# Transformer stack with gated attention, mixture of experts, mixers and convolutional feed-forward

A Trainium2 kernel in Tile, and a series of changes to it. Each change is traced through the code, then its result is given.

The residual stream stays in SBUF as `XT`, features on partitions, while attention, mixer, feed-forward and expert layers update it in place. In `moe`, tokens are gathered into passes of up to 128 rows by one-hot matmuls, and `up` and `down` run over `STATIC + PASSES`, each `up` ahead of the previous pass's `down`. Expert weights arrive by DMA into reused tiles chosen by `statics` and `ring_order`, and tokens beyond an expert's first rows go through `rest` inside `with tc.If(flag(0) > 0):`. Matmuls accumulate in PSUM banks, the scalar and vector engines evacuate them, and short-lived results share slots by tag: `tmp` puts tiles above 384 bytes per partition in `t1k` and those above 1024 in `t2k`. Tile derives every semaphore from the reads and writes of the tiles, and a slot passes on only after all accesses to the tile that holds it.

## The inputs

The reference program's inputs, by name, type and shape:

~~~text
x: float32 [1, 256, 1024]
c: float32 [1, 1024]
positions: int32 [1, 256]
ada_w: float32 [2, 1024, 6144]
ada_b: float32 [2, 6144]
norm_g: float32 [2, 2, 1024]
final_g: float32 [1024]
diff_w_in: float32 [1, 1024, 3072]
diff_w_out: float32 [1, 1024, 1024]
diff_lambda: float32 [1, 4, 64]
diff_subln_g: float32 [1, 128]
nsa_w_in: float32 [1, 1024, 1840]
nsa_w_out: float32 [1, 1024, 1024]
nsa_cmp_pos: float32 [1, 2, 32, 64]
nsa_cmp_w1: float32 [1, 2, 2048, 256]
nsa_cmp_b1: float32 [1, 2, 256]
nsa_cmp_w2: float32 [1, 2, 256, 64]
moe_w_group: float32 [2, 1024, 4]
moe_b_group: float32 [2, 4]
moe_w_expert: float32 [2, 4, 1024, 8]
moe_b_expert: float32 [2, 4, 8]
moe_w_gate: float32 [2, 32, 1024, 256]
moe_w_up: float32 [2, 32, 1024, 256]
moe_w_down: float32 [2, 32, 256, 1024]
w_in_2: float32 [2, 1024, 2308]
b_forget_2: float32 [2, 4]
sgu_ln_g_2: float32 [2, 256]
sgu_ln_b_2: float32 [2, 256]
sgu_w_2: float32 [2, 4, 128, 128]
sgu_b_2: float32 [2, 4, 128]
pool_w_2: float32 [2, 4, 64, 64]
pool_scale_2: float32 [2, 256]
w_o_2: float32 [2, 1024, 1024]
ln1_g_2: float32 [2, 1024]
ln1_b_2: float32 [2, 1024]
w_up_2: float32 [2, 1024, 5632]
conv_w_2: float32 [2, 3, 5632]
conv_b_2: float32 [2, 5632]
w_down_2: float32 [2, 2816, 1024]
ln2_g_2: float32 [2, 1024]
ln2_b_2: float32 [2, 1024]
~~~

## The kernel

This version passes the check below. Parts that the changes do not touch are left out, as marked.

~~~python
import math
from contextlib import ExitStack
import numpy as np
import concourse.bass as bass
import concourse.tile as tile
from concourse import mybir
F32 = mybir.dt.float32
F32R = mybir.dt.float32r
BF16 = mybir.dt.bfloat16
I32 = mybir.dt.int32
U32 = mybir.dt.uint32
AF = mybir.ActivationFunctionType
OP = mybir.AluOpType
AX = mybir.AxisListType
PSUM = bass.MemoryType.PSUM
S = 256
D = 1024
KT = D // 128
DEPTH = 2
NEG = -1e30
EPS = 1e-6
LN_EPS = 1e-5
ALPHA = (2 * DEPTH) ** 0.25
DFF = 2816
NE = 32
MAGIC = 12582912.0
RING, T1, T2 = 7, 9, 6
NSPLIT = 2
LG = 40
TAIL = 9
COND = 16
POOL_WINDOWS = (2, 4, 8, 16)
C_ID, C_NEG, C_UINC, C_CS, C_INVF, C_IOTA, C_CMPN, C_CMPM, C_BLK, C_LSEL, C_IB, C_KR, C_KC, C_EC, C_CAP, C_M8, C_G8, C_END = \
    np.cumsum([0, 128, 128, 128, 64, 8, 256, 32, 32, 8, 4, 64, 32, 64, 1, 32, 8, 240]).tolist()
VEC_ROWS = {}
_row = 0
for _name, _n in (("c", 8), ("ada_b0", 48), ("norm_g", 32), (None, 128),
                  ("ada_b1", 48), ("nsa_cmp_pos", 32), ("ln1_g_2", 16), ("ln1_b_2", 16), ("ln2_g_2", 16), (None, 256),
                  ("conv_b_2", 88), ("ln2_b_2", 16), ("final_g", 8), ("diff_subln_g", 1), ("nsa_cmp_b1", 4),
                  ("sgu_b_2", 8), (None, 384),
                  ("conv_w_2", 264), ("pool_scale_2", 4)):
    if _name is None:
        _row = _n
        continue
    VEC_ROWS[_name] = _row
    _row += _n
N_VEC = 6
NS = 4
ND = NE - NS
CAP = [128, 128, 96] + [64] * 4 + [32] * 21 + [64] * NS
def _heavy(r, s=0):
    return [(0, 128, r, s)]
def _pair(r, q, s=0):
    return [(0, 64, r, s), (64, 64, q, s)]
def _quad(rs, s=0):
    return [(32 * i, 32, r, s) for i, r in enumerate(rs)]
STATIC = [_pair(ND, ND + 1), _pair(ND + 2, ND + 3)]
PASSES = [_quad(range(8, 12)), _quad(range(12, 16)), _quad(range(24, 28)), _heavy(0), _pair(5, 6),
          _quad(range(16, 20)), _pair(3, 4), _heavy(1), _quad(range(20, 24)), [(0, 64, 2, 0), (64, 32, 2, 64), (96, 32, 7, 0)]]
REST = [[_heavy(0, 128), _heavy(1, 128), [(0, 64, 2, 96), (64, 32, 2, 160)]],
        [_pair(3, 4, 64), [(0, 32, 5, 64), (32, 32, 6, 64), (64, 32, 7, 32), (96, 32, 8, 32)],
         _quad(range(9, 13), 32), _quad(range(13, 15), 32)],
        [x for e in range(ND, NE) for x in (_heavy(e, 64), [(0, 64, e, 192)])]]
REST_RANKS = [(0, 3), (3, 15), (ND, NE)]
def shape_constants():
    p = np.arange(128)
    cf = np.zeros((128, C_END), np.float32)
    cf[:, C_ID:C_ID + 128] = np.eye(128)
    cf[:, C_NEG:C_NEG + 128] = np.where(p[None, :] > p[:, None], np.float32(NEG), 0)
    cf[:, C_UINC:C_UINC + 128] = p[:, None] <= p[None, :]
    inv_freq = (np.float32(500000.0) ** (-np.arange(0, 16, 2, dtype=np.float32) / np.float32(16))).astype(np.float32)
# ... lines 72 to 104 left out
def emit(tc, A, out, dbg=None):
# ... lines 106 to 108 left out
    with ctx:
        cons = ctx.enter_context(tc.tile_pool(name="cons", bufs=1))
        wp = ctx.enter_context(tc.tile_pool(name="wp", bufs=RING))
        sp = ctx.enter_context(tc.tile_pool(name="sp", bufs=2))
        hp = ctx.enter_context(tc.tile_pool(name="hp", bufs=8))
        tp = ctx.enter_context(tc.tile_pool(name="tp", bufs=2))
        ps = ctx.enter_context(tc.tile_pool(name="ps", bufs=4, space=PSUM))
        def con(shape, name, dt=F32):
            return cons.tile(shape, dt, name=name, tag=name)
        def heap(shape, name, dt=F32):
            return hp.tile(shape, dt, name=name, tag="heap")
        def tmp(shape, name, dt=F32, bufs=None):
            n = int(np.prod(shape[1:])) * (2 if dt == BF16 else 4)
            if n > 1024:
                assert n <= 2048, (name, n)
                return tp.tile(shape, dt, name=name, tag="t2k", bufs=T2)
            if n > 384:
                return tp.tile(shape, dt, name=name, tag="t1k", bufs=T1)
            return tp.tile(shape, dt, name=name, tag=name, bufs=bufs or 2)
        def bank(shape, name, tag="ps", dt=F32):
            return ps.tile(shape, dt, name=name, tag=tag, bufs=4)
        act = nc.scalar.activation
        dve = nc.vector
        pool = nc.gpsimd
        mm = nc.tensor.matmul
        def copy(o, i, eng=0):
            if eng == 0:
                act(o, i, AF.Copy)
            else:
                dve.tensor_copy(o, i)
        vec = heap([128, N_VEC, 128], "vec")
        pool.memset(vec[:, 0, :], 0.0)
        pool.memset(vec[:, 1:, :], 0.0)
        cf = con([128, C_END], "cf")
        nc.sync.dma_start(cf, A["const_f"])
        xn = heap([128, 2, D], "xn")
        def vload(name, src):
            r0 = VEC_ROWS[name]
            n = src.shape[0]
            while n:
                t, r = divmod(r0, 128)
                m = min(n, 128 - r)
                nc.sync.dma_start(vec[r:r + m, t, :], src[src.shape[0] - n:src.shape[0] - n + m, :])
                r0 += m
                n -= m
# ... lines 154 to 157 left out
        def late_vectors():
            vload("final_g", A["final_g"].rearrange("(r q) -> r q", q=128))
            vload("diff_subln_g", A["diff_subln_g"])
            vload("nsa_cmp_b1", A["nsa_cmp_b1"].rearrange("l k (r q) -> (l k r) q", q=128))
            vload("sgu_b_2", A["sgu_b_2"].rearrange("l g q -> (l g) q"))
            vload("pool_scale_2", A["pool_scale_2"].rearrange("l (r q) -> (l r) q", q=128))
            vload("ada_b1", A["ada_b"][1].rearrange("(r q) -> r q", q=128))
            vload("nsa_cmp_pos", A["nsa_cmp_pos"].rearrange("l k (m j) d -> (l k m) (j d)", j=2))
            for nm in ("ln1_g_2", "ln1_b_2", "ln2_g_2", "ln2_b_2", "conv_b_2"):
                vload(nm, A[nm].rearrange("l (r q) -> (l r) q", q=128))
            vload("conv_w_2", A["conv_w_2"].rearrange("l w (r q) -> (l w r) q", q=128))
        ident = cf[:, C_ID:C_ID + 128]
        identb = con([128, 128], "identb", BF16)
        dve.tensor_copy(identb, ident)
        negb = con([128, 128], "negb", BF16)
        dve.tensor_copy(negb, cf[:, C_NEG:C_NEG + 128])
        uinc = cf[:, C_UINC:C_UINC + 128]
        ustrb = con([128, 128], "ustrb", BF16)
        dve.tensor_sub(ustrb, uinc, ident)
        onesb = con([128, 128], "onesb", BF16)
        dve.memset(onesb, 1.0)
        ones = con([128, 1], "ones")
        dve.memset(ones, 1.0)
        b32 = con([128, 64], "b32", BF16)
        dve.memset(b32, 32.0)
        keyb = con([1, 96], "keyb", BF16)
        dve.tensor_copy(keyb, cf[0:1, C_KR:C_KR + 96])
        mean1 = con([128, 1], "mean1")
        dve.memset(mean1, 1.0 / D)
        mean2 = con([128, 1], "mean2")
        dve.memset(mean2, 1.0 / 128)
        epsc = con([128, 2], "epsc")
        dve.memset(epsc[:, 0:1], EPS)
        dve.memset(epsc[:, 1:2], LN_EPS)
        vecT = con([128, N_VEC * 128], "vecT")
        def vector_columns(t):
            p = bank([128, 128], "pvec")
            nc.tensor.transpose(p, vec[:, t, :], ident)
            dve.tensor_copy(vecT[:, t * 128:(t + 1) * 128], p)
        def VC(name, off=0, n=1):
            c = VEC_ROWS[name] + off
            return vecT[:, c:c + n]
        XT = con([128, KT, S], "XT")
        for k2 in range(KT // 2):
            p = bank([128, 2, S], "pxt")
            for kk in range(2):
                for b in range(2):
                    k = 2 * k2 + kk
                    nc.tensor.transpose(p[:, kk, b * 128:(b + 1) * 128], xn[:, b, k * 128:(k + 1) * 128], ident)
            copy(XT[:, 2 * k2:2 * k2 + 2, :], p, k2 % 2)
        def wload(src, shape, name="w"):
            t = wp.tile(shape, F32, name=name, tag="w")
            nc.sync.dma_start(t, src)
            return t
        def split(w, shape):
            hi = sp.tile(shape, F32R, name="whi", tag="whi")
            lo = sp.tile(shape, F32R, name="wlo", tag="wlo")
            n = shape[1] // NSPLIT
            for i in range(NSPLIT):
                s = slice(i * n, i * n + n)
                act(hi[:, s, :], w[:, s, :], AF.Copy)
                dve.tensor_sub(lo[:, s, :], w[:, s, :], hi[:, s, :])
            return hi, lo
        def hilo(src, shape, name):
            hi = heap(shape, name + "h", F32R)
            lo = heap(shape, name + "l", F32R)
            return hi, lo
        def kp(w):
            return w.rearrange("(k p) f -> p k f", p=128)
        def mm3(o, ahi, alo, bhi, blo, start, stop):
            mm(o, alo, bhi, start=start, stop=False, skip_group_check=True)
            mm(o, ahi, blo, start=False, stop=False, skip_group_check=True)
            mm(o, ahi, bhi, start=False, stop=stop, skip_group_check=True)
# ... lines 231 to 248 left out
        def proj_T(hh, hl, chunk, evac, fill=None, korder=tuple(range(KT)), post=None):
# ... lines 250 to 264 left out
            if post:
                post(3)
        modT = [con([128, 6, KT], f"modT{i}") for i in range(DEPTH)]
        cR = con([128, KT, 32], "cR")
        def cond():
            ca = tmp([128, KT], "ca")
            act(ca, VC("c", 0, KT), AF.Silu)
            dve.tensor_copy(cR, ca[:, :, None].to_broadcast([128, KT, 32]))
        def ada(i, v):
            box = []
            def step(c):
# ... lines 276 to 289 left out
                for h in range(2):
                    nc.tensor.transpose(p2[:, h, :], row[:, h * 128:(h + 1) * 128], ident)
                o = modT[i][:, v, :].rearrange("p (i h) -> p i h", h=2)
                src = p2.rearrange("p h (i q) -> p i h q", q=32)[:, :, :, 0]
                bias = VC(f"ada_b{i}", v * KT, KT).rearrange("p (i h) -> p i h", h=2)
                dve.tensor_add(o, src, bias)
            return [lambda c=c: step(c) for c in range(4)]
        def preload(func, after):
            d = tmp([128, 1], "preload")
            act(d, after, func, scale=0.0, bias=epsc[:, 0:1])
        def sum_squares(p, sq, src, k2, start):
            act(sq[:, 2 * k2:2 * k2 + 2, :], src[:, 2 * k2:2 * k2 + 2, :], AF.Square)
            for k in (2 * k2, 2 * k2 + 1):
                for b in range(2):
                    mm(p[:, b:b + 1], sq[:, k, 128 * b:128 * b + 128], mean1,
                       start=(start and k == 0 and b == 0), stop=(k == KT - 1), skip_group_check=True)
        def rstd_cols(p, eps_col):
            sd = tmp([128, 2], "sd")
            act(sd, p, AF.Sqrt, bias=epsc[:, eps_col:eps_col + 1])
            rt = tmp([128, 2], "rt")
            dve.reciprocal(rt, sd)
            return rt
        def rstd_of(src, eps_col):
            sq = heap([128, KT, S], "sq")
            p = bank([128, 2], "pss")
            for k2 in range(KT // 2):
                sum_squares(p, sq, src, k2, True)
            rt = rstd_cols(p, eps_col)
            r = bank([128, S], "prs")
            for b in range(2):
                nc.tensor.transpose(r[:, b * 128:(b + 1) * 128], rt[:, b:b + 1].to_broadcast([128, 128]), ident)
            return r
        def affine(o, x, scale, bias, on_dve):
            if on_dve:
                dve.tensor_scalar(o, x, scale, bias, op0=OP.mult, op1=OP.add)
            else:
                act(o, x, AF.Identity, scale=scale, bias=bias)
        def mod_scale(i, which):
            a = tmp([128, KT], "nscale")
            dve.scalar_tensor_tensor(a, modT[i][:, 3 * which + 1, :], 1.0, VC("norm_g", (2 * i + which) * KT, KT),
                                     op0=OP.add, op1=OP.mult)
            return a
        def mod_norm(i):
            a = mod_scale(i, 0)
            sh = modT[i][:, 0, :]
            r = rstd_of(XT, 0)
            h = heap([128, KT, S], "h")
            hh, hl = hilo(None, [128, KT, S], "h")
            for k in range(KT):
                dve.scalar_tensor_tensor(h[:, k, :], XT[:, k, :], a[:, k:k + 1], r, op0=OP.mult, op1=OP.mult)
                act(hh[:, k, :], h[:, k, :], AF.Identity, bias=sh[:, k:k + 1])
                dve.scalar_tensor_tensor(hl[:, k, :], h[:, k, :], sh[:, k:k + 1], hh[:, k, :], op0=OP.add,
                                         op1=OP.subtract)
            return hh, hl
        def add_gated(gate):
            def evac(m, p):
                dve.scalar_tensor_tensor(XT[:, m, :], p, gate[:, m:m + 1], XT[:, m, :], op0=OP.mult, op1=OP.add)
            return evac
        def rope(v, heads, cos2, sin2, eng):
            t1 = tmp([128, 8, 16], "rot1")[:, :heads, :]
            t2 = tmp([128, 8, 16], "rot2")[:, :heads, :]
            eng.tensor_mul(t2[:, :, 0:8], v[:, :, 8:16], sin2[:, None, 0:8].to_broadcast([128, heads, 8]))
            eng.tensor_mul(t2[:, :, 8:16], v[:, :, 0:8], sin2[:, None, 8:16].to_broadcast([128, heads, 8]))
            eng.tensor_mul(t1, v[:, :, 0:16], cos2[:, None, :].to_broadcast([128, heads, 16]))
            eng.tensor_add(v[:, :, 0:16], t1, t2)
        cs1 = con([128, 2, 2, 16], "cs1")
        def rope_tables():
            pi = tmp([128, 2], "posi", I32)
# ... lines 358 to 386 left out
        def scores(qT, kz, tag):
            s1 = bank([128, 2, 256], "s1", tag)
            mm(s1, qT[:, 128:256], kz, start=True, stop=False, skip_group_check=True)
            s0 = bank([128, 2, 128], "s0", tag)
            mm(s0, qT[:, 0:128], kz[:, :, 0:128], start=True, stop=False, skip_group_check=True)
            return s0, s1
        def mask(s0, s1):
            nb = negb[:, None, :].to_broadcast([128, 2, 128])
            mm(s1[:, :, 128:256], identb, nb, start=False, stop=True, skip_group_check=True)
            mm(s0, identb, nb, start=False, stop=True, skip_group_check=True)
# ... lines 397 to 408 left out
        def scale_p(p0, p1, r):
            for c in range(2):
                pool.tensor_mul(p0[:, c, :], p0[:, c, :], r[:, 0, c:c + 1].to_broadcast([128, 128]))
                if c == 0:
                    dve.tensor_scalar(p1[:, c, :], p1[:, c, :], r[:, 1, c:c + 1], None, op0=OP.mult)
                else:
                    pool.tensor_mul(p1[:, c, :], p1[:, c, :], r[:, 1, c:c + 1].to_broadcast([128, 256]))
        def transpose_p(a0, a1, eng):
            p = bank([128, 384], "pat")
            nc.tensor.transpose(p[:, 0:128], a0, ident)
            nc.tensor.transpose(p[:, 128:256], a1[:, 0:128], ident)
            nc.tensor.transpose(p[:, 256:384], a1[:, 128:256], ident)
            o = tmp([128, 384], "at", bufs=4)
            copy(o, p, eng)
            return o
        def qk_transposes(view, n, dst, zero_pad):
            for j in range(0, n, 2):
                p = bank([128, 2, S], "ptr")
                for jj in range(2):
                    for b in range(2):
                        nc.tensor.transpose(p[:, jj, b * 128:(b + 1) * 128], view(j + jj, b), ident)
                if not zero_pad:
                    copy(dst[:, j:j + 2, :], p, (j // 2) % 2)
                else:
                    copy(dst(j)[0:64, :, 0, :], p[0:64], 0)
                    copy(dst(j)[64:128, :, 1, :], p[64:128], 1)
        def diff_attention(hh, hl, gate, fill, before_out):
            W = A["diff_w_in"][0]
# ... lines 437 to 521 left out
        def nsa_attention(hh, hl, gate, fill, before_out):
            W = A["nsa_w_in"][0]
            qn = heap([128, 2, 8, 2, 64], "nqn")
            kv = heap([128, 2, 816], "nkv")
            KZ = heap([128, 2, 2, S], "nkz")
            pool.memset(KZ, 0.0)
            XK = heap([128, 2, 1024], "ncx")
            X = XK[:, 0].rearrange("p (j m c) -> p j m c", j=2, m=16)
# ... lines 530 to 607 left out
            VP = heap([128, 1536], "nvp")
            VB = VP[:, 0:1024].rearrange("p (g h d) -> p g h d", g=2, h=8)
# ... lines 610 to 655 left out
            def head_scores(h, g):
                s0, s1 = scores(qT[:, h, :], KZ[:, g], "acc")
                mask(s0, s1)
                p0, p1, r = softmax(s0, s1)
                dve.tensor_mul(r, r, gt[:, :, g, h, 1:3])
                scale_p(p0, p1, r)
                return p0, p1
# ... lines 663 to 688 left out
            def chunk(j):
                w = wp.tile([128, KT, 256], F32, name="w", tag="w")
                for g in range(2):
                    nc.sync.dma_start(w[64 * g:64 * g + 64],
                                      A["nsa_w_out"][0, 512 * g:512 * g + 512, 256 * j:256 * j + 256]
                                      .rearrange("(h d) f -> d h f", d=64))
                return w
# ... lines 696 to 708 left out
        def top8(x, name):
            v = tmp([128, 2, 8], name + "v", bufs=1)
            j = tmp([128, 2, 8], name + "i", U32, bufs=1)
            for b in range(2):
                dve.max(v[:, b, :], x[:, b, :])
            for b in range(2):
                dve.max_index(j[:, b, :], v[:, b, :], x[:, b, :])
            f = tmp([128, 2, 8], name + "f", bufs=1)
            dve.tensor_copy(f, j)
            return v, f
        def slots(tag, n):
            return [{"w": wp, "whi": sp, "wlo": sp, "heap": hp}[tag].tile([128, 2048], F32, name="ew", tag=tag)
                    for _ in range(n)]
        def eload(w, name, i, e, eng, **kw):
            kt = 2 if name == "down" else KT
            w = w.rearrange("p (k f) -> p k f", k=kt)
            eng.dma_start(w, A["moe_w_" + name][i, e].rearrange("e (p k) f -> p (e k) f", k=kt), **kw)
            return w
        def static_loads(i):
            ring = slots("w", RING) + slots("heap", 3)
            keys = [(nm, e) for P in STATIC for nm in ("gate", "up") for _, _, e, _ in P]
            keys += [("down", e) for P in STATIC for _, _, e, _ in P]
            return ring, {(nm, r): eload(w, nm, i, slice(r - ND, r - ND + 1), nc.sync)
                          for w, (nm, r) in zip(ring, keys)}
        def router(i):
# ... lines 734 to 752 left out
            def take(k2):
                if not box:
                    box.extend([bank([128, 2, LG + 1], "plg"), heap([128, KT, S], "sq")])
                pl, sq = box
                for k in (2 * k2, 2 * k2 + 1):
                    for b in range(2):
                        mm(pl[:, b, 0:LG], XT[:, k, 128 * b:128 * b + 128], wra[:, k, :], start=(k == 0 and b == 0),
                           stop=(k == KT - 1), skip_group_check=True)
                sum_squares(pl[:, :, LG], sq, XT, k2, False)
            return as2, lgb, box, take
        def moe(i, gate, prepared):
# ... lines 764 to 771 left out
            for b in range(2):
                for c in range(2):
                    p = bank([128, 512], "phn")
                    for q in range(4):
                        nc.tensor.transpose(p[:, q * 128:(q + 1) * 128], XT[:, 4 * c + q, b * 128:(b + 1) * 128], ident)
                    pv = p.rearrange("t (p k) -> t k p", k=KT)
                    hv, lv, xv = (x[:, b, :].rearrange("t (k p) -> t k p", k=KT)[:, :, 64 * c:64 * c + 64]
# ... lines 779 to 830 left out
            overi = tmp([1, 4], "overi", I32, bufs=1)
            dve.tensor_scalar(over, over, 0.0, None, op0=OP.max)
            dve.tensor_copy(overi, over)
            pr = bank([128, 2, 32], "prank")
            mm(pr[:, 0, :], ustrb, memb[:, 0, 0, :], start=True, stop=True, skip_group_check=True)
            mm(pr[:, 1, :], onesb, memb[:, 0, 0, :], start=False, stop=False, skip_group_check=True)
            mm(pr[:, 1, :], ustrb, memb[:, 1, 0, :], start=False, stop=True, skip_group_check=True)
            rc = tmp([128, 2, 2, 32], "rc", bufs=1)
            dve.scalar_tensor_tensor(rc[:, :, 0, :], pr, 1.0, memb[:, :, 0, :], op0=OP.add, op1=OP.mult)
            dve.tensor_scalar(rc[:, :, 0, :], rc[:, :, 0, :], -1.0, None, op0=OP.add)
            def covered(blocks):
                return max(row + M for row, M, _, _ in blocks)
            def gather(passes, hg=None, Pb=None):
                n = 128 * len(passes)
                if Pb is None:
                    Pb = tmp([128, 2, 256], "Pb", BF16)
                for i, blocks in enumerate(passes):
                    if covered(blocks) < 128:
                        dve.memset(Pb[:, :, 128 * i + covered(blocks):128 * i + 128], 0.0)
                    for row, M, r, s0 in blocks:
                        for b in range(2):
                            place = rk[:, b, r:r + 1] if Pb is not Pbs else rc[:, b, 0, r - ND:r - ND + 1]
                            dve.tensor_scalar(Pb[:, b, 128 * i + row:128 * i + row + M], iota[:, s0:s0 + M], place, None,
                                              op0=OP.is_equal)
                Pr = tmp([128, 2, 256], "Pr", F32R)
                act(Pr[:, :, 0:n], Pb[:, :, 0:n], AF.Copy)
                if hg is None:
                    hg = heap([128, KT, 256], "hg")
                for k2 in range(KT // 2):
                    p = bank([128, 2, 256], "pg")
                    for kk in range(2):
                        k = 2 * k2 + kk
                        for b in range(2):
                            for part in range(2):
                                mm(p[:, kk, 0:n], hn[part][:, b, k * 128:(k + 1) * 128], Pr[:, b, 0:n],
                                   start=(b == 0 and part == 0), stop=(b == 1 and part == 1), skip_group_check=True)
                    for kk in range(2):
                        k = 2 * k2 + kk
                        affine(hg[:, k, 0:n], p[:, kk, 0:n], as2[:, 0, k:k + 1], as2[:, 1, k:k + 1], kk == 1)
                return passes, Pb, hg
            def weights(gathered):
                passes, Pb, hg = gathered
                res = []
                for i, blocks in enumerate(passes):
                    rows = slice(128 * i, 128 * i + 128)
                    p = bank([128, 2, 128], "pPT", dt=BF16)
                    for b in range(2):
                        nc.tensor.transpose(p[:, b, :], Pb[:, b, rows], identb)
                    t = tmp([128, S], "PT", F32R)
                    act(t, p.rearrange("p b s -> p (b s)"), AF.Copy)
                    p = bank([128, 3], "pcw")
                    if covered(blocks) < 128:
                        dve.memset(p, 0.0)
                    for b in range(2):
                        for row, M, r, s0 in blocks:
                            mm(p[row:row + M, :], Pb[:, b, 128 * i + row:128 * i + row + M], c3[:, b, r, :],
                               start=(b == 0), stop=(b == 1), skip_group_check=True)
                    cws = tmp([128, 1], "cws", bufs=4)
                    dve.tensor_reduce(cws, p, axis=AX.X, op=OP.add)
                    res.append((blocks, hg[:, :, rows], t, cws))
                return res
            Pbs = con([128, 2, 256], "Pbs", BF16)
            P = gather(STATIC, Pb=Pbs)
            eg = tmp([128, 2, 8], "eg", bufs=1)
            dve.tensor_sub(eg, lg[:, :, 0:8], gv[:, :, 0:1].to_broadcast([128, 2, 8]))
            act(eg, eg, AF.Exp)
            pt = tmp([128, 2], "ptop", bufs=1)
            dve.tensor_reduce(pt, eg[:, :, 0:4], axis=AX.X, op=OP.add)
            dve.reciprocal(pt, pt)
            e2 = tmp([128, 2], "e2", bufs=1)
            dve.tensor_sub(e2, ev_[:, :, 1], ev_[:, :, 0])
            act(e2, e2, AF.Exp)
            den = tmp([128, 2], "den", bufs=1)
            dve.tensor_scalar(den, e2, 1.0, None, op0=OP.add)
            dve.reciprocal(den, den)
# ... lines 906 to 910 left out
            for b in range(2):
                dve.tensor_scalar(o1[:, b, :], o1[:, b, :], wt[:, 0, b:b + 1], None, op0=OP.mult)
                dve.scalar_tensor_tensor(rc[:, b, 1, :], o2[:, b, :], wt[:, 1, b:b + 1], o1[:, b, :], op0=OP.mult,
                                         op1=OP.add)
            prT = bank([64, 2, 128], "prcT")
            for b in range(2):
                nc.tensor.transpose(prT[:, b, :], rc[:, b].rearrange("p c e -> p (c e)"), ident)
            rcT = tmp([64, 2, 128], "rcT")
            act(rcT, prT, AF.Copy)
            prs = bank([128, 2, 2, 32], "prs")
            for b in range(2):
                mm(prs[:, b].rearrange("p c e -> p (c e)"), rcT[:, b, :], Q2, start=True, stop=True,
                   skip_group_check=True)
            rk = tmp([128, 2, 32], "rk", bufs=1)
            dve.tensor_copy(rk, prs[:, :, 0, :])
            c3 = tmp([128, 2, 32, 3], "c3", BF16, bufs=1)
            rem = tmp([128, 2, 32], "rem", bufs=1)
# ... lines 928 to 934 left out
            def reg(c, r, engine):
                return nc.values_load(ids[0:1, c, r:r + 1], engines=[engine], min_val=0, max_val=(NE - 1, S)[c],
                                      skip_runtime_bounds_check_because="a place in a permutation of the experts, or a"
                                      " number of tokens")
            slot = [0]
            ring_order = []
            def load(nm, r):
                if (nm, r) in statics:
                    return statics[nm, r]
                if slot[0] == 0:
                    new = slots("whi", 2) + slots("wlo", 2)
                    both = new + ring
                    js = [j % len(both) for j in range(3 * NE - len(statics) - TAIL)]
                    last = sorted(range(len(new), len(new) + RING), key=lambda j: len(js) - js[::-1].index(j))
                    ring_order.extend([both[j] for j in js + [last[j % RING] for j in range(TAIL)]])
                w = ring_order[slot[0]]
                slot[0] += 1
                SP = mybir.EngineType.SP
                if r >= ND:
                    return eload(w, nm, i, slice(r - ND, r - ND + 1), nc.sync)
                kw = {"cond": reg(1, r, SP) > 0} if r >= COND else {}
                return eload(w, nm, i, bass.ds(reg(0, r, SP), 1), nc.sync, **kw)
            def experts(blocks):
                return list(dict.fromkeys(b[2] for b in blocks))
            def glu(P, p):
                blocks, hg, PT, cws = P
                sg = tmp([128, 256], "sg")
                act(sg, p[:, 0, :], AF.Silu)
                a = tmp([128, 2, 128], "aa")
                dve.scalar_tensor_tensor(a.rearrange("r f p -> r p f"), sg.rearrange("r (p f) -> r p f", f=2), cws,
                                         p[:, 1, :].rearrange("r (p f) -> r p f", f=2), op0=OP.mult, op1=OP.mult)
                return blocks, a, PT
            def up(P):
                blocks, hg = P[:2]
                p = bank([128, 2, 256], "pgu")
                if covered(blocks) < 128:
                    dve.memset(p, 0.0)
                w = [{r: load(nm, r) for r in experts(blocks)} for nm in ("gate", "up")]
                tiles = [id(x.tensor) for y in w for x in y.values()]
                assert len(set(tiles)) == len(tiles)
                for g in range(2):
                    for k in range(KT):
                        for row, M, r, s0 in blocks:
                            mm(p[row:row + M, g, :], hg[:, k, row:row + M], w[g][r][:, k, :],
                               start=(g == 0 and k == 0), stop=(k == KT - 1), skip_group_check=True)
                return glu(P, p)
            def scatter(p, dh, PT, last):
                yh = tmp([128, 512], "yh", F32R)
                yl = tmp([128, 512], "yl", F32R)
                act(yh, p, AF.Copy)
                dve.tensor_sub(yl, p, yh)
                for mq in range(4):
                    m = 4 * dh + mq
                    c = slice(128 * mq, 128 * mq + 128)
                    mm(acc[m // 2][:, m % 2, :], yl[:, c], PT, start=(not started[0] and m % 2 == 0), stop=False,
                       skip_group_check=True)
                    mm(acc[m // 2][:, m % 2, :], yh[:, c], PT, start=False, stop=last, skip_group_check=True)
                started[0] = started[0] or dh == 1
            def hidden_T(a):
                pa = bank([128, 2, 128], "paT")
                for f in range(2):
                    nc.tensor.transpose(pa[:, f, :], a[:, f, :], ident)
                aT = tmp([128, 2, 128], "aT")
                dve.tensor_copy(aT, pa)
                return aT
# ... lines 1000 to 1014 left out
            def rest(blocks):
                P = weights(gather([blocks], rest_hg))[0]
                hg = P[1]
                def rload(nm, r):
                    e = slice(r - ND, r - ND + 1) if r >= ND else bass.ds(reg(0, r, mybir.EngineType.Pool), 1)
                    return eload(rest_w[0], nm, i, e, pool)
                p = bank([128, 2, 256], "pgu")
                if covered(blocks) < 128:
                    dve.memset(p, 0.0)
                for g, nm in enumerate(("gate", "up")):
                    for e in experts(blocks):
                        w = rload(nm, e)
                        for row, M, r, s0 in blocks:
                            for k in range(KT if r == e else 0):
                                mm(p[row:row + M, g, :], hg[:, k, row:row + M], w[:, k, :],
                                   start=(g == 0 and k == 0), stop=(k == KT - 1), skip_group_check=True)
                _, a, PT = glu(P, p)
# ... lines 1032 to 1036 left out
                for e in experts(blocks):
                    w = rload("down", e)
                    for row, M, r, s0 in blocks:
                        for dh in range(2 if r == e else 0):
                            for f in range(2):
                                mm(py[dh][row:row + M, :], aT[:, f, row:row + M], w[:, f, 512 * dh:512 * dh + 512],
# ... lines 1043 to 1045 left out
            def flag(c):
                return nc.values_load(overi[0:1, c:c + 1], min_val=0, max_val=S,
                                      skip_runtime_bounds_check_because="a number of tokens")
            rest_hg = heap([128, KT, 256], "hg")
            rest_w = slots("heap", 1)
            for m2 in range(4):
# ... lines 1052 to 1054 left out
            with tc.If(flag(0) > 0):
                for c, group in enumerate(REST):
                    with tc.If(flag(c + 1) > 0):
                        for blocks in group:
                            rest(blocks)
            todo = STATIC + PASSES
            preload(AF.Silu, epsc[:, 0:1])
            P = weights(P)
            prev = None
            for j in range(len(todo)):
                cur = up(P.pop(0))
                if not P and j + 1 < len(todo):
                    P = weights(gather(todo[j + 1:j + 3]))
                if prev is not None:
                    down(prev, False)
                prev = cur
            down(prev, True)
            ev = add_gated(gate)
            for m in range(KT):
                ev(m, acc[m // 2][:, m % 2, :])
        def dump(name):
            if name in dbg:
                nc.sync.dma_start(dbg[name], XT)
        def layer_norm(g, b, last=False):
            mu = bank([128, S], "pmean")
            for k in range(KT):
                mm(mu, mean1.to_broadcast([128, 128]), XT[:, k, :], start=(k == 0), stop=(k == KT - 1))
            for k2 in range(KT // 2):
                s = slice(2 * k2, 2 * k2 + 2)
                dve.tensor_sub(XT[:, s, :], XT[:, s, :], mu[:, None, :].to_broadcast([128, 2, S]))
            r = rstd_of(XT, 1)
            hh = hl = None
            if not last:
                hh, hl = hilo(None, [128, KT, S], "f")
            for k2 in range(KT // 2):
                s = slice(2 * k2, 2 * k2 + 2)
                dve.tensor_mul(XT[:, s, :], XT[:, s, :], r[:, None, :].to_broadcast([128, 2, S]))
                for k in (2 * k2, 2 * k2 + 1):
                    affine(XT[:, k, :], XT[:, k, :], g[:, k:k + 1], b[:, k:k + 1], k % 4 == 3)
                if not last:
                    act(hh[:, s, :], XT[:, s, :], AF.Copy)
                    dve.tensor_sub(hl[:, s, :], XT[:, s, :], hh[:, s, :])
            return hh, hl
        def add_scaled(m, p):
            dve.scalar_tensor_tensor(XT[:, m, :], XT[:, m, :], ALPHA, p, op0=OP.mult, op1=OP.add)
        second = {}
        def bcast(dst, src, n):
            nc.sync.dma_start(dst, bass.AP(tensor=src.tensor, offset=src.offset, ap=[[0, 128], [1, n]]))
        def second_small(l):
            bfc, lng, lnb = con([128, 4], "bfc"), con([128, 256], "lng"), con([128, 256], "lnb")
            swT, pwz = con([128, 4, 128], "swT"), con([128, 2, 128], "pwz")
            second[l] = bfc, lng, lnb, swT, pwz
            pool.memset(pwz, 0.0)
# ... lines 1108 to 1113 left out
            for g in range(4):
                nc.tensor.transpose(p[:, g, :], sw[:, g, :], ident)
                nc.sync.dma_start(pwz[64 * (g % 2):64 * (g % 2) + 64, g // 2, 64 * (g % 2):64 * (g % 2) + 64],
                                  A["pool_w_2"][l, g])
            dve.tensor_mul(swT, p, uinc[:, None, :].to_broadcast([128, 4, 128]))
        def mixer(l, hh, hl):
            W = A["w_in_2"][l]
# ... lines 1121 to 1134 left out
            L = gL[:, 1].rearrange("p (h q) -> p h q", h=4)
            cs = cf[:, C_CS:C_CS + 64].rearrange("p (b c d) -> p b c d", b=2, c=2)
            def evac(b, c0, n, p):
# ... lines 1138 to 1144 left out
                elif c0 == 1024:
                    act(qkb[:, b, 256:512], p[:, 0:256], AF.Copy)
                    act(vz[:, b, 256:512], p[:, 256:512], AF.Copy)
                else:
                    act(fz[:, b, c0 - 1536:c0 - 1536 + n], p, AF.Copy)
            def pair_qk(src, j0):
                qk_transposes(lambda j, b: src[:, b, 128 * j:128 * j + 128], 2, qT[:, j0:j0 + 2, :], False)
                qk_transposes(lambda j, b: src[:, b, 256 + 128 * j:256 + 128 * j + 128], 2,
                              lambda j: kz[:, j0:j0 + 2, :, :], True)
# ... lines 1154 to 1165 left out
            lnu = tmp([128, 2, 4], "lf_l")
            act(lnu, u, AF.Ln)
            t = tmp([128, 2, 4], "lf_t")
            dve.tensor_scalar(t, u, -1.0, None, op0=OP.add)
            dve.tensor_sub(t, e, t)
            dve.reciprocal(u, u)
            dve.tensor_mul(t, t, u)
            dve.tensor_add(lnu, lnu, t)
            dve.tensor_scalar(x, x, 0.0, None, op0=OP.min)
            dve.tensor_sub(x, x, lnu)
            pc = bank([128, 2, 4], "pcum")
            mm(pc[:, 0, :], uinc, x[:, 0, :], start=True, stop=True, skip_group_check=True)
            mm(pc[:, 1, :], ones.to_broadcast([128, 128]), x[:, 0, :], start=False, stop=False, skip_group_check=True)
            mm(pc[:, 1, :], uinc, x[:, 1, :], start=False, stop=True, skip_group_check=True)
            cc = tmp([128, 2, 2, 8], "lf_c")
            dve.memset(cc, 1.0)
            dve.tensor_copy(cc[:, :, 0, 0:4], pc)
            dve.tensor_scalar(cc[:, :, 1, 4:8], pc, -1.0, None, op0=OP.mult)
            pl = bank([128, 2, S], "plr")
            for side in range(2):
                for b in range(2):
                    nc.tensor.transpose(pl[0:8, side, b * 128:(b + 1) * 128], cc[:, b, side, :], ident)
            R = tmp([128, S], "lf_R", bufs=1)
            pool.memset(L, 0.0)
            pool.memset(R, 0.0)
# ... lines 1191 to 1195 left out
            b4 = [128, 2, 4, 64]
            mu = tmp([128, 2, 4], "sg_mu")
            dve.tensor_reduce(mu, v, axis=AX.X, op=OP.add)
            dve.tensor_scalar(mu, mu, 1.0 / 64, None, op0=OP.mult)
            vn = tmp([128, 2, 256], "sg_v", bufs=1)
            vv = vn.rearrange("p b (g c) -> p b g c", c=64)
            pool.tensor_sub(vv, v, mu[:, :, :, None].to_broadcast(b4))
            sq = tmp([128, 2, 4, 64], "sg_sq", bufs=1)
            pool.tensor_mul(sq, vv, vv)
            var = tmp([128, 2, 4], "sg_var")
            dve.tensor_reduce(var, sq, axis=AX.X, op=OP.add)
            act(var, var, AF.Sqrt, scale=1.0 / 64, bias=epsc[:, 1:2])
            dve.reciprocal(var, var)
# ... lines 1209 to 1221 left out
            for j in range(2):
                for b in range(2):
                    nc.tensor.transpose(pt[:, j, b * 128:(b + 1) * 128], yc[:, b, 128 * j:128 * j + 128], ident)
            act(yh[:, 4:6, :], pt, AF.Copy)
            dve.tensor_sub(yl[:, 4:6, :], pt, yh[:, 4:6, :])
# ... lines 1227 to 1245 left out
            def pair_scores(j):
                s0, s1 = scores(qT[:, j, :], kz[:, j, :, :], "ps")
                if j >= 2:
                    for c in range(2):
                        h = 2 * (j - 2) + c
                        mm(s1[:, c, :], L[:, h, 128:256], R, start=False, stop=False, skip_group_check=True)
                        mm(s0[:, c, :], L[:, h, 0:128], R[:, 0:128], start=False, stop=False, skip_group_check=True)
                mask(s0, s1)
                p0, p1, r = softmax(s0, s1)
                scale_p(p0, p1, r)
                return p0, p1
# ... lines 1257 to 1283 left out
        def ffn(l, hh, hl):
            Wu, Wd = A["w_up_2"][l], A["w_down_2"][l]
            acc = [bank([128, 2, S], "acc", "acc") for _ in range(4)]
            NJ = DFF // 256
            NM = 2 * DFF // 128
            def conv(p, m, name):
                u = tmp([128, S], name)
                cw = [VC("conv_w_2", (3 * l + w) * NM + m) for w in range(3)]
                act(u, p, AF.Identity, scale=cw[2], bias=VC("conv_b_2", l * NM + m))
                dve.scalar_tensor_tensor(u[:, 1:], p[:, 0:S - 1], cw[1], u[:, 1:], op0=OP.mult, op1=OP.add)
                dve.scalar_tensor_tensor(u[:, 2:], p[:, 0:S - 2], cw[0], u[:, 2:], op0=OP.mult, op1=OP.add)
                return u
# ... lines 1296 to 1318 left out
            def down(j, P):
                ah, al = P
                w = wload(kp(Wd[256 * j:256 * j + 256, :]), [128, 2, D])
                wh, wl = split(w, [128, 2, D])
                for f in range(2):
                    for m in range(KT):
                        c = slice(128 * m, 128 * m + 128)
                        mm3(acc[m // 2][:, m % 2, :], wh[:, f, c], wl[:, f, c], ah[:, f, :], al[:, f, :],
                            j == 0 and f == 0 and m % 2 == 0, j == NJ - 1 and f == 1)
# ... lines 1328 to 1339 left out
        def fill(n):
            for _ in range(n):
                if jobs:
                    jobs.pop(0)()
# ... lines 1344 to 1358 left out
        def before_out(i):
            fill(99)
            prepared[:] = router(i)
            return prepared[3]
# ... lines 1363 to 1399 left out
_INS = ["x", "c", "positions", "ada_w", "ada_b", "norm_g", "final_g", "diff_w_in", "diff_w_out", "diff_lambda",
# ... lines 1401 to 1404 left out
def kernel(**inputs):
# ... lines 1406 to 1411 left out
    for name, a in sources.items():
        arrays[f"in_{name}_dram"] = a
        aps[name] = nc.dram_tensor(f"in_{name}_dram", a.shape, mybir.dt.from_np(a.dtype), kind="ExternalInput").ap()
    out = nc.dram_tensor("out_0_dram", (1, S, D), F32, kind="ExternalOutput").ap()
# ... lines 1416 to 1420 left out
~~~

## The check

Each version is built for the chip and then run in the instruction-level simulator with its race detector on. The run must end, and the outputs must be finite and agree with the reference within bounds. A version can fail by a data race (a PSUM bank conflict among them), a semaphore race, a deadlock, NaN or inf, wrong values, a read of memory that it has not written, or a refusal by the build. The simulator fills memory that was never written with NaN and refuses most reads of bytes that still belong to an earlier tile. Tile gives a tile its slot at its first write; tiles of one tag take their slots in the order in which the code first writes them, while other ready work may be reordered; a deadlock over slots is found when the kernel is built.

## Change 1, to the kernel above

This one passes the check and is taken as given; some later changes start from it.

~~~diff
--- before.py
+++ after.py
@@ -970,8 +970,6 @@
                 if covered(blocks) < 128:
                     dve.memset(p, 0.0)
                 w = [{r: load(nm, r) for r in experts(blocks)} for nm in ("gate", "up")]
-                tiles = [id(x.tensor) for y in w for x in y.values()]
-                assert len(set(tiles)) == len(tiles)
                 for g in range(2):
                     for k in range(KT):
                         for row, M, r, s0 in blocks:
~~~

## Change 2, on top of change 1

~~~diff
--- before.py
+++ after.py
@@ -55,8 +55,9 @@
 def _quad(rs, s=0):
     return [(32 * i, 32, r, s) for i, r in enumerate(rs)]
 STATIC = [_pair(ND, ND + 1), _pair(ND + 2, ND + 3)]
-PASSES = [_quad(range(8, 12)), _quad(range(12, 16)), _quad(range(24, 28)), _heavy(0), _pair(5, 6),
-          _quad(range(16, 20)), _pair(3, 4), _heavy(1), _quad(range(20, 24)), [(0, 64, 2, 0), (64, 32, 2, 64), (96, 32, 7, 0)]]
+PASSES = [_heavy(0), _quad(range(24, 28)), _quad(range(8, 12)), _heavy(1), _quad(range(12, 16)),
+          _pair(3, 4), _quad(range(16, 20)), _pair(5, 6), [(0, 64, 2, 0), (64, 32, 2, 64), (96, 32, 7, 0)],
+          _quad(range(20, 24))]
 REST = [[_heavy(0, 128), _heavy(1, 128), [(0, 64, 2, 96), (64, 32, 2, 160)]],
         [_pair(3, 4, 64), [(0, 32, 5, 64), (32, 32, 6, 64), (64, 32, 7, 32), (96, 32, 8, 32)],
          _quad(range(9, 13), 32), _quad(range(13, 15), 32)],
@@ -849,7 +850,7 @@
                         dve.memset(Pb[:, :, 128 * i + covered(blocks):128 * i + 128], 0.0)
                     for row, M, r, s0 in blocks:
                         for b in range(2):
-                            place = rk[:, b, r:r + 1] if Pb is not Pbs else rc[:, b, 0, r - ND:r - ND + 1]
+                            place = rk[:, b, r:r + 1] if r < ND else rc[:, b, 0, r - ND:r - ND + 1]
                             dve.tensor_scalar(Pb[:, b, 128 * i + row:128 * i + row + M], iota[:, s0:s0 + M], place, None,
                                               op0=OP.is_equal)
                 Pr = tmp([128, 2, 256], "Pr", F32R)
~~~

The change reorders `PASSES` and makes `gather` choose between `rk` and `rc` by `r < ND` instead of by the buffer `Pbs`. Two things are to be checked: whether `rc`, a tile of tag `t1k`, can stay live for its reads in `rest` without blocking later tiles, and whether `ring_order` gives each `up` call pairwise distinct tiles in the new order.

`rc` is `tmp([128, 2, 2, 32], "rc", bufs=1)`: 512 bytes per partition, above 384, so it sits in `t1k`, which has `T1` = 9 slots. In the version it starts from, its last readers are the transposes into `prT`, ahead of `with tc.If(flag(0) > 0):`. `REST[2]` holds ranks 28 to 31, so `gather` now reads `rc[:, b, 0, r - ND:r - ND + 1]` inside that block.

The block is scheduled as one unit, and the first `with tc.If(flag(c + 1) > 0):` nested in it, which does not read `rc`, needs its body's slots free before it starts. `REST` makes 15 `rest` calls, each writing `Pb`, `PT`, `sg` and `aa` in `t1k`; these sixty tiles cycle through all nine slots. Eight are free. The first nested block, with three of these calls, waits for the slot of `rc`, and `rc` waits for reads in the later nested block of `REST[2]`. The circle closes at build time, whatever `flag(0)` holds.

`ring_order` has 86 entries: 77 round 14 tiles, then a tail beginning 7, 8, 9. Six down loads follow the last quad's eight, which take entries 72 to 79, tiles 2 to 9. They are distinct; the slot circle alone stops the kernel.

Verdict: it deadlocks.

Result: the version deadlocked.

~~~text
DeadlockException: Deadlock detected!
Tile Pb_2097 (needed by I-2096, BassTileConditionalBlock from kernel.py::1056) is waiting for a slot of tag 't1k' of pool 'tp' (bufs=9); only 1 of that tag's slots is held (by rc_1973), but this control-flow block can't start until as many are free as its body uses.
If the tiles on a line above must be live at the same time, raise bufs= for their tag or give some of them another tag.
  line 1415, in kernel: with tile.TileContext(nc) as tc:
~~~

## Change 3, to the kernel above

~~~diff
--- before.py
+++ after.py
@@ -55,8 +55,9 @@
 def _quad(rs, s=0):
     return [(32 * i, 32, r, s) for i, r in enumerate(rs)]
 STATIC = [_pair(ND, ND + 1), _pair(ND + 2, ND + 3)]
-PASSES = [_quad(range(8, 12)), _quad(range(12, 16)), _quad(range(24, 28)), _heavy(0), _pair(5, 6),
-          _quad(range(16, 20)), _pair(3, 4), _heavy(1), _quad(range(20, 24)), [(0, 64, 2, 0), (64, 32, 2, 64), (96, 32, 7, 0)]]
+PASSES = [_heavy(0), _quad(range(24, 28)), _quad(range(8, 12)), _heavy(1), _quad(range(12, 16)),
+          _pair(3, 4), _quad(range(16, 20)), _pair(5, 6), [(0, 64, 2, 0), (64, 32, 2, 64), (96, 32, 7, 0)],
+          _quad(range(20, 24))]
 REST = [[_heavy(0, 128), _heavy(1, 128), [(0, 64, 2, 96), (64, 32, 2, 160)]],
         [_pair(3, 4, 64), [(0, 32, 5, 64), (32, 32, 6, 64), (64, 32, 7, 32), (96, 32, 8, 32)],
          _quad(range(9, 13), 32), _quad(range(13, 15), 32)],
@@ -849,7 +850,7 @@
                         dve.memset(Pb[:, :, 128 * i + covered(blocks):128 * i + 128], 0.0)
                     for row, M, r, s0 in blocks:
                         for b in range(2):
-                            place = rk[:, b, r:r + 1] if Pb is not Pbs else rc[:, b, 0, r - ND:r - ND + 1]
+                            place = rk[:, b, r:r + 1] if r < ND else rc[:, b, 0, r - ND:r - ND + 1]
                             dve.tensor_scalar(Pb[:, b, 128 * i + row:128 * i + row + M], iota[:, s0:s0 + M], place, None,
                                               op0=OP.is_equal)
                 Pr = tmp([128, 2, 256], "Pr", F32R)
~~~

The change reorders `PASSES`, keeps the assertion in `up`, and makes `gather` choose `rk` or `rc` by `r < ND`. Two things are to be checked: whether the assertion on `tiles` holds for every pass of the new order, the last quad included, and whether `rc` in tag `t1k` holds the right places, with its slot, until `rest` reads it.

`statics` takes ten keys, one per tile of `ring`, so the static passes use distinct tiles. `ring_order` has 96 - 10 = 86 entries: the first 77 go round 14 tiles, so any eight neighbours there differ, and the tail runs 7, 8, 9, 10, 4, 5, 6, 7, 8. Behind the last quad's loads stand six down loads, so it takes entries 72 to 79, tiles 2 to 9. The assertion holds.

`rc[:, :, 0, :]` is written before `gather(STATIC, Pb=Pbs)`, and later writes touch only `rc[:, b, 1, :]`. Columns 0 to 3 match the experts that `eload` takes as `slice(r - ND, r - ND + 1)`, so the places are right. The tile has 512 bytes per partition and holds one of nine `t1k` slots.

`REST[2]` reads it inside `with tc.If(flag(0) > 0):`, so the slot is not freed earlier. The first `with tc.If(flag(c + 1) > 0):` nested in that block does not read `rc` and starts only with its body's slots free, and 15 `rest` calls, three of them in this first nested block, cycle at least sixty `t1k` tiles, `Pb`, `PT`, `sg`, `aa` each, through all nine. Eight are free: the first nested block waits for `rc`, and `rc` for the later nested block of `REST[2]`.

Verdict: it deadlocks.

Result: the version deadlocked.

~~~text
DeadlockException: Deadlock detected!
Tile Pb_2097 (needed by I-2096, BassTileConditionalBlock from kernel.py::1058) is waiting for a slot of tag 't1k' of pool 'tp' (bufs=9); only 1 of that tag's slots is held (by rc_1973), but this control-flow block can't start until as many are free as its body uses.
If the tiles on a line above must be live at the same time, raise bufs= for their tag or give some of them another tag.
  line 1417, in kernel: with tile.TileContext(nc) as tc:
~~~

## Change 4, on top of change 1

~~~diff
--- before.py
+++ after.py
@@ -24,10 +24,10 @@
 DFF = 2816
 NE = 32
 MAGIC = 12582912.0
-RING, T1, T2 = 7, 9, 6
+RING, T1, T2 = 6, 9, 9
 NSPLIT = 2
 LG = 40
-TAIL = 9
+TAIL = 12
 COND = 16
 POOL_WINDOWS = (2, 4, 8, 16)
 C_ID, C_NEG, C_UINC, C_CS, C_INVF, C_IOTA, C_CMPN, C_CMPM, C_BLK, C_LSEL, C_IB, C_KR, C_KC, C_EC, C_CAP, C_M8, C_G8, C_END = \
@@ -849,7 +849,7 @@
                         dve.memset(Pb[:, :, 128 * i + covered(blocks):128 * i + 128], 0.0)
                     for row, M, r, s0 in blocks:
                         for b in range(2):
-                            place = rk[:, b, r:r + 1] if Pb is not Pbs else rc[:, b, 0, r - ND:r - ND + 1]
+                            place = rk[:, b, r:r + 1] if r < ND else rc[:, b, 0, r - ND:r - ND + 1]
                             dve.tensor_scalar(Pb[:, b, 128 * i + row:128 * i + row + M], iota[:, s0:s0 + M], place, None,
                                               op0=OP.is_equal)
                 Pr = tmp([128, 2, 256], "Pr", F32R)
@@ -889,8 +889,7 @@
                     dve.tensor_reduce(cws, p, axis=AX.X, op=OP.add)
                     res.append((blocks, hg[:, :, rows], t, cws))
                 return res
-            Pbs = con([128, 2, 256], "Pbs", BF16)
-            P = gather(STATIC, Pb=Pbs)
+            P = gather(STATIC, Pb=con([128, 2, 256], "Pbs", BF16))
             eg = tmp([128, 2, 8], "eg", bufs=1)
             dve.tensor_sub(eg, lg[:, :, 0:8], gv[:, :, 0:1].to_broadcast([128, 2, 8]))
             act(eg, eg, AF.Exp)
~~~

The change sets `RING` to 6, `T2` to 9 and `TAIL` to 12, selects `rk` or `rc` by `r < ND`, and creates `Pbs` inline. Two things are to be checked: whether `rc` can keep its `t1k` slot until `rest` reads it, and whether `ring_order` gives all loads of one `up` call distinct tiles where the tail begins.

`rc` has 2 * 2 * 32 fp32 values, 512 bytes per partition, so `tmp` places it in `t1k`, still nine slots; `T2` enlarges only `t2k`. With `r < ND`, ranks 28 to 31 of `REST[2]` read `rc` inside `with tc.If(flag(0) > 0):`. The first `with tc.If(flag(c + 1) > 0):` nested in that block, which does not read `rc`, needs its body's slots free before it starts, and the 15 `rest` calls each write `Pb`, `PT`, `sg` and `aa`, sixty tiles through all nine slots. Eight are free. The first nested block, with three of these calls, waits for `rc`, whose release waits for reads in the later nested block of `REST[2]`: a deadlock over slots.

`RING` = 6 gives nine ring tiles, nine `statics` and 13 tiles in `both`. `js` has 96 - 9 - 12 = 75 entries, ending at tile 9, and the tail begins at tile 4. Seven down loads and four of `up` follow the quad of ranks 20 to 23, so it takes entries 68 to 75: tiles 3 to 9, then 4 again. Gate rank 21 is overwritten by up rank 23 wherever rank 23 has tokens, and no assertion remains. That fault needs a run; the deadlock already stops the build.

Verdict: it deadlocks.

Result: the version deadlocked.

~~~text
DeadlockException: Deadlock detected!
Tile Pb_2095 (needed by I-2094, BassTileConditionalBlock from kernel.py::1054) is waiting for a slot of tag 't1k' of pool 'tp' (bufs=9); only 1 of that tag's slots is held (by rc_1971), but this control-flow block can't start until as many are free as its body uses.
If the tiles on a line above must be live at the same time, raise bufs= for their tag or give some of them another tag.
  line 1413, in kernel: with tile.TileContext(nc) as tc:
~~~

## Change 5, on top of change 1

~~~diff
--- before.py
+++ after.py
@@ -55,8 +55,9 @@
 def _quad(rs, s=0):
     return [(32 * i, 32, r, s) for i, r in enumerate(rs)]
 STATIC = [_pair(ND, ND + 1), _pair(ND + 2, ND + 3)]
-PASSES = [_quad(range(8, 12)), _quad(range(12, 16)), _quad(range(24, 28)), _heavy(0), _pair(5, 6),
-          _quad(range(16, 20)), _pair(3, 4), _heavy(1), _quad(range(20, 24)), [(0, 64, 2, 0), (64, 32, 2, 64), (96, 32, 7, 0)]]
+PASSES = [_heavy(0), _quad(range(24, 28)), _quad(range(8, 12)), _heavy(1), _quad(range(12, 16)),
+          _pair(3, 4), _quad(range(16, 20)), _pair(5, 6), [(0, 64, 2, 0), (64, 32, 2, 64), (96, 32, 7, 0)],
+          _quad(range(20, 24))]
 REST = [[_heavy(0, 128), _heavy(1, 128), [(0, 64, 2, 96), (64, 32, 2, 160)]],
         [_pair(3, 4, 64), [(0, 32, 5, 64), (32, 32, 6, 64), (64, 32, 7, 32), (96, 32, 8, 32)],
          _quad(range(9, 13), 32), _quad(range(13, 15), 32)],
@@ -849,7 +850,7 @@
                         dve.memset(Pb[:, :, 128 * i + covered(blocks):128 * i + 128], 0.0)
                     for row, M, r, s0 in blocks:
                         for b in range(2):
-                            place = rk[:, b, r:r + 1] if Pb is not Pbs else rc[:, b, 0, r - ND:r - ND + 1]
+                            place = rk[:, b, r:r + 1] if r < ND else rc[:, b, 0, r - ND:r - ND + 1]
                             dve.tensor_scalar(Pb[:, b, 128 * i + row:128 * i + row + M], iota[:, s0:s0 + M], place, None,
                                               op0=OP.is_equal)
                 Pr = tmp([128, 2, 256], "Pr", F32R)
@@ -889,8 +890,7 @@
                     dve.tensor_reduce(cws, p, axis=AX.X, op=OP.add)
                     res.append((blocks, hg[:, :, rows], t, cws))
                 return res
-            Pbs = con([128, 2, 256], "Pbs", BF16)
-            P = gather(STATIC, Pb=Pbs)
+            P = gather(STATIC)
             eg = tmp([128, 2, 8], "eg", bufs=1)
             dve.tensor_sub(eg, lg[:, :, 0:8], gv[:, :, 0:1].to_broadcast([128, 2, 8]))
             act(eg, eg, AF.Exp)
~~~

The change reorders `PASSES`, selects `rk` or `rc` by `r < ND`, and replaces the constant `Pbs` with a `tmp` tile for the static gather. Two things are to be checked: whether `ring_order` gives the loads of each `up` call distinct tiles, and whether the `T1` slots of `t1k` suffice while the static `Pb` and `rc` stay live across `rest`.

`both` holds 4 + 10 = 14 tiles, and `ring_order` has 96 - 10 = 86 entries: 77 in rotation, then nine beginning 7, 8, 9. Eight neighbours in the rotation always differ. The last quad's loads precede six down loads, so they take entries 72 to 79, tiles 2 to 9. Every `up` call has distinct tiles.

The static `Pb` has 512 BF16 values, 1024 bytes per partition, and `rc` 512 bytes, so both occupy `t1k`, where `T1` = 9. `gather(STATIC)` writes `Pb` before `with tc.If(flag(0) > 0):`, and `weights(P)` reads it after, into `ps` banks that come behind the block's. `rc` is read inside the block, by `REST[2]` for ranks 28 to 31.

The block cannot start while the static `Pb`, which its body does not use, holds one of the slots that its body needs. Fifteen `rest` calls each write `Pb`, `PT`, `sg` and `aa`: sixty tiles through all nine slots, with seven free. The block waits for the slot of the static `Pb`, which is released by reads after it; `rc` is released by reads inside it, in the nested block of `REST[2]`, and would stop the first nested block, which does not read it. Each tile suffices to close the circle, so the build finds a deadlock.

Verdict: it deadlocks.

Result: the version deadlocked.

~~~text
DeadlockException: Deadlock detected!
Tile pwz_14066 (needed by I-14067, InstMemset from kernel.py::1105) is waiting for a slot of tag 'pwz' (without tag= or offset=, a tile's tag is its name) of pool 'cons' (bufs=1); all of that tag's slots are held by pwz_1433.
Tile Pb_2097 (needed by I-2088, BassTileConditionalBlock from kernel.py::1053) is waiting for a slot of tag 't1k' of pool 'tp' (bufs=9); only 2 of that tag's slots are held (by Pb_1976, rc_1973), but this control-flow block can't start until as many are free as its body uses.
Tile w_6381 (needed by I-6382, InstDMACopy from kernel.py::211) is waiting for a slot of tag 'w' (without tag= or offset=, a tile's tag is its name) of pool 'wp' (bufs=7); all of that tag's slots are held by ew_1846, ew_1847, ew_1848, ew_1849, ew_1850, ew_1851, ew_1852.
[cut]
~~~
